# A change to a kernel

A Trainium2 kernel in Tile. Each change is traced through the code before it is run; then its result is given, and at the end why.

## The inputs

From the reference program:

~~~python
D_MODEL = 2048
BATCH = 1
SEQ = 512
DEPTH = 1
CONV_WIDTH = D_MODEL // 2
CONV_KERNEL = 31
ATTN_WIDTH = D_MODEL - CONV_WIDTH
N_HEADS = 16
HEAD_DIM = ATTN_WIDTH // N_HEADS
MIX_WIDTH = CONV_WIDTH + ATTN_WIDTH
DILATED_PATTERNS = ((128, 1), (512, 4), (2048, 16))
SPLITS = (CONV_WIDTH, CONV_WIDTH, CONV_WIDTH, ATTN_WIDTH, ATTN_WIDTH, ATTN_WIDTH, ATTN_WIDTH)
IN_WIDTH = sum(SPLITS)
SPLIT_POINTS = tuple(int(i) for i in np.cumsum(SPLITS)[:-1])
RMS_EPS = 1e-6
LN_EPS = 1e-5
MASK_VALUE = -1e30
kernel_name = "hybrid_conformer_conv_dilated_attn"
_drawn_inputs = setup_inputs
def setup_inputs(seed: int = 0) -> dict:
    key = jax.random.key(seed)
    ks = jax.random.split(key, 13)
    f32 = jnp.float32
    nrm = lambda k, shape, scale: jax.random.normal(k, shape, f32) * scale
    return {
        "x": nrm(ks[0], (BATCH, SEQ, D_MODEL), 1.0),
        "norm_g": 1.0 + nrm(ks[1], (DEPTH, D_MODEL), 0.02),
        "w_in": nrm(ks[2], (DEPTH, D_MODEL, IN_WIDTH), D_MODEL ** -0.5),
        "conv_w": nrm(ks[3], (DEPTH, CONV_KERNEL, CONV_WIDTH), CONV_KERNEL ** -0.5),
        "conv_b": nrm(ks[4], (DEPTH, CONV_WIDTH), 0.01),
        "conv_norm_g": 1.0 + nrm(ks[5], (DEPTH, CONV_WIDTH), 0.02),
        "conv_norm_b": nrm(ks[6], (DEPTH, CONV_WIDTH), 0.01),
        "conv_pw_w": nrm(ks[7], (DEPTH, CONV_WIDTH, CONV_WIDTH), CONV_WIDTH ** -0.5),
        "conv_pw_b": nrm(ks[8], (DEPTH, CONV_WIDTH), 0.01),
        "q_norm_g": 1.0 + nrm(ks[9], (DEPTH, HEAD_DIM), 0.02),
        "k_norm_g": 1.0 + nrm(ks[10], (DEPTH, HEAD_DIM), 0.02),
        "w_out": nrm(ks[11], (DEPTH, MIX_WIDTH, D_MODEL), MIX_WIDTH ** -0.5),
    }
def setup_inputs(seed=0):
    import zlib
    import numpy as np
    out = dict(_drawn_inputs(seed))
    spreads = {}
    factors = {'norm_g': 6.809,
     'conv_b': 36.335,
     'conv_norm_g': 33.959,
     'conv_norm_b': 64.0,
     'conv_pw_b': 52.396,
     'q_norm_g': 8.0,
     'k_norm_g': 8.0}
    for name, (base, spread) in spreads.items():
        noise = np.random.default_rng([zlib.crc32(name.encode()), seed]).standard_normal(out[name].shape)
        drawn = base * np.exp(spread * noise) if base else spread * noise
        out[name] = jnp.asarray(drawn.astype(out[name].dtype))
    for name, factor in factors.items():
        out[name] = (out[name] * factor).astype(out[name].dtype)
    return out
~~~

## The kernel

This version passes the check below. Parts that the changes do not touch are left out, as marked.

~~~python
import math
from contextlib import ExitStack
import numpy as np
import concourse.bass as bass
import concourse.tile as tile
from concourse import mybir
from concourse._compat import with_exitstack
F32 = mybir.dt.float32
R32 = mybir.dt.float32r
F16 = mybir.dt.float16
BF16 = mybir.dt.bfloat16
I32 = mybir.dt.int32
AF = mybir.ActivationFunctionType
OP = mybir.AluOpType
AX = mybir.AxisListType
P = 128
S = 512
D = 2048
C = 1024
KC = D // P
NT = S // P
TAPS = 31
DH = 64
RING = 8
PARTS = 4
FIRST = 2
SLOTS = 35
LP = 4
H = S // 2
WARM = 9
KU = 4
PERIOD = {0: 32, 1: 32}
PHASE = 2
START = 180
NORM_FROM = 37
PACE = 1230
RMS_EPS = 1e-6
LN_EPS = 1e-5
QK_SHIFT = 10
P_SHIFT = 14
V_SHIFT = 13
G_SHIFT = 8
TOP = 15
GROUPS = [("vg", 0), ("vg", 1), ("vg", 2), ("vg", 3), ("q", 0), ("k", 0), ("v", 0), ("bg", 0), ("q", 1), ("k", 1), ("v", 1),
          ("ag", 0), ("ag", 1), ("bg", 1), ("pw", 0), ("pw", 1)]
GROUPS += [(kind, g) for kind in ("wb", "wa") for g in range(4)]
OUT_K = {"wb": (2,), "wa": (3, 0, 1)}
SEVEN = (("vg", 3), ("q", 0), ("v", 0))
LAST_SEVEN = SEVEN[-1]
SUM_FROM = 58
SUM_STEP = 10
PACE_2 = 1480
MEASURE = 12
IN_W1 = [g for g in GROUPS if g[0] in ("vg", "q", "k", "v", "ag", "bg")]
def count_table():
    d = 384 + np.arange(P)[:, None] - np.arange(S)[None, :]
    n = np.zeros(d.shape)
    for window, step in ((128, 1), (512, 4), (2048, 16)):
        n += (d >= 0) & (d <= window) & (d % step == 0)
    return np.where(n > 0, np.log(np.maximum(n, 1.0)), -1e30).astype(np.float32)
class Weighed:
    def __init__(self, engine):
        self.engine, self.load = engine, 0.0
    def __getattr__(self, name):
        def call(out, src, *args, **kw):
            n = max(math.prod(a.shape[1:]) for a in (out, src) if hasattr(a, "shape"))
            self.load += (START if n >= H else START // 2) + n * 25 // 24
            return getattr(self.engine, name)(out, src, *args, **kw)
        return call
@with_exitstack
def layer(ctx: ExitStack, tc: tile.TileContext, xt, w1, w2, w3, g_in, conv_w, conv_b,
          ln_g, ln_b, pw_b, q_g, k_g, table, out):
    nc = tc.nc
    A, G, T = nc.scalar, nc.gpsimd, nc.tensor
    V = Weighed(nc.vector)
    pool = lambda name, bufs, **kw: ctx.enter_context(tc.tile_pool(name=name, bufs=bufs, **kw))
    PS = bass.MemoryType.PSUM
    const = pool("const", 1)
    raw_pool = pool("raw", RING)
    part_pool = pool("parts", PARTS)
    slots = pool("slots", SLOTS)
    tmp = pool("tmp", 4)
    small = pool("small", 4)
    wide = pool("wide", 8)
    att = pool("att", 4)
    lin_ps = pool("lin_ps", LP, space=PS)
    s_ps = pool("s_ps", 8 - LP, space=PS)
    ctx.enter_context(tc.manual_schedule())
    def slot(name):
        return slots.tile([P, S], F32, name=name, tag="slot")
    def wide_tile(name, shape, dt):
        return wide.tile(shape, dt, name=name, tag="wide")
    def temp(name, dt=F32, shape=None):
        return tmp.tile(shape or [P, S], dt, name=name, tag="tmp")
    def col(name, **kw):
        return small.tile([P, 1], F32, name=name, **kw)
    calendar = {}
    clock = [-1]
    def after(n, fn):
        calendar.setdefault(clock[0] + max(n, 1), []).append(fn)
    ones = const.tile([P, P], F32, name="ones")
    V.memset(ones, 1.0)
    ones16 = const.tile([P, P], BF16, name="ones16")
    V.memset(ones16, 1.0)
    gcol = const.tile([P, KC], F32, name="gcol")
    nc.scalar.dma_start(gcol, g_in)
    A.activation(small.tile([P, 1], F32, name="warm", bufs=1), ones[:, 0:1], AF.Copy)
    cw = const.tile([P, 8, TAPS], F32, name="cw")
    cb = const.tile([P, 8], F32, name="cb")
    lng = const.tile([P, 8], F32, name="lng")
    lnb = const.tile([P, 8], F32, name="lnb")
    pwb = const.tile([P, 8], F32, name="pwb")
    qg = const.tile([P, DH], F32, name="qg")
    kg = const.tile([P, DH], F32, name="kg")
    tab = const.tile([P, S], F32, name="tab")
    wz = const.tile([P, P], F16, name="wz")
    G.memset(wz, 0.0)
    wps = s_ps.tile([P, S], F32, name="ps_s")
    for _ in range(WARM):
        T.matmul(wps, wz, wz[:, None, :].to_broadcast([P, NT, P]), start=True, stop=True)
    half = const.tile([P, 1], F32, name="half")
    G.memset(half, -0.5)
    jp = temp("jp", I32, [P, P])
    G.iota(jp, pattern=[[1, P]], base=0, channel_multiplier=-1)
    ident = const.tile([P, P], F16, name="ident")
    V.tensor_scalar(ident, jp, 0.0, None, op0=OP.is_equal)
    def load_consts():
        for t, src in ((cw, conv_w), (cb, conv_b), (lng, ln_g), (lnb, ln_b), (pwb, pw_b), (tab, table)):
            nc.sync.dma_start(t, src)
        for t, src in ((qg, q_g), (kg, k_g)):
            nc.sync.dma_start(t, src.partition_broadcast(P))
    gmax = const.tile([P, 1], F32, name="gmax")
    ginv = const.tile([P, 1], F32, name="ginv")
    gp = qg
    sc = const.tile([P, 1], F32, name="sc")
    nsc = const.tile([P, 1], F32, name="nsc")
    def rsqrt(ap):
        G.tensor_tensor(ap, ap, half.to_broadcast(list(ap.shape)), op=OP.pow)
    def pow2_floor(ap):
        V.tensor_scalar(ap.bitcast(I32), ap.bitcast(I32), 0x7F800000, None, op0=OP.bitwise_and)
    def score_consts():
        V.tensor_mul(gp, qg, kg)
        V.tensor_reduce(gmax, gp, axis=AX.X, op=OP.max, apply_absolute_value=True)
        V.tensor_scalar(gmax, gmax, 1e-30, None, op0=OP.max)
        pow2_floor(gmax)
        V.reciprocal(ginv, gmax)
        V.tensor_scalar(gp, gp, ginv, None, op0=OP.mult)
        f = 2.0 ** (-2 * QK_SHIFT) * DH ** -0.5
        V.tensor_scalar(sc, gmax, f, None, op0=OP.mult)
        V.tensor_scalar(nsc, gmax, -f, None, op0=OP.mult)
        V.tensor_scalar(tab, tab, ginv, 1.0 / f, op0=OP.mult, op1=OP.mult)
    junk = const.tile([P, KU * S], mybir.dt.uint8, name="junk")
    def row_squares(src, acc, n, scale=1.0):
        with nc.allow_low_precision(reason="a bound"):
            A.activation(junk[:, :n], src, AF.Square, scale=scale, accum_out=acc)
    def bound(name, sums, done, top=TOP):
        bufs = 8 if name == "w" else 1
        scale = small.tile([P, 1], F32, name=f"{name}s", bufs=bufs)
        inv = small.tile([P, 1], F32, name=f"{name}i", bufs=bufs)
        n = sums.shape[-1]
        def sum_up():
            ps = s_ps.tile([P, S], F32, name="ps_s")
            T.matmul(ps[:, 0:n], ones16, sums, start=True, stop=True)
            V.tensor_reduce(scale, ps[:, 0:n], axis=AX.X, op=OP.add)
            G.tensor_scalar(scale, scale, 1e-30, 2.0 ** (-2 * top), op0=OP.max, op1=OP.mult)
            rsqrt(scale)
        def finish():
            pow2_floor(scale)
            V.reciprocal(inv, scale)
            done(scale, inv)
        after(2, sum_up)
        after(4, finish)
    gs = const.tile([P, KC], F32, name="gs")
    xinv = const.tile([P, 1], F32, name="xinv")
    def x_consts():
        gsq = small.tile([P, 1], BF16, name="gsq", bufs=1)
        row_squares(gcol, gsq, KC)
        def done(scale, inv):
            V.tensor_scalar(gs, gcol, scale, None, op0=OP.mult)
            V.tensor_copy(xinv, inv)
        after(2, lambda: bound("g", gsq, done, G_SHIFT))
    scales = {}
    def u_consts():
        usq = small.tile([P, 2], BF16, name="usq", bufs=1)
        row_squares(lng, usq[:, 0:1], 8, scale=33.0 * 2 ** 0.5)
        row_squares(lnb, usq[:, 1:2], 8, scale=2 ** 0.5)
        after(2, lambda: bound("u", usq, lambda s, i: scales.update(u=(s, i))))
    units = []
    for kind, g in GROUPS:
        if kind == "pw":
            units += [(w2, g, p, kind, g) for p in range(8 // KU)]
        elif kind in OUT_K:
# ... lines 193 to 201 left out
    def load(i, cuts=(0, KU)):
        if i < len(units):
            w, g, p = units[i][:3]
            raw[i] = raw_pool.tile([P, KU, S], F32, name="wf")
            for a, b in zip(cuts, cuts[1:]):
                load_part(i, a, b)
    def load_part(i, a, b):
        w, g, p = units[i][:3]
        nc.sync.dma_start(raw[i][:, a:b, :], w[g, :, p * KU + a:p * KU + b, :])
    def measure(i):
        if n_exact <= i < len(units):
# ... lines 213 to 215 left out
            if group not in sums:
                sums[group] = small.tile([P, len(mine)], BF16, name="wsum")
# ... lines 218 to 223 left out
    def exact_hi(n):
        i, k = divmod(n, KU)
        wt = parts[i, k] = part_pool.tile([P, 2, S], R32, name="wr", tag="part")
        A.activation(wt[:, 0], raw[i][:, k], AF.Copy)
    def exact_lo(n):
        i, k = divmod(n, KU)
        wt = parts[i, k]
        V.tensor_tensor(wt[:, 1], raw[i][:, k], wt[:, 0].bitcast(F32), op=OP.subtract)
        if k == KU - 1:
            raw.pop(i)
            load(i + RING)
            after(max(6, 32 - 3 * i - 5 * (8 - RING)), lambda: measure(i + RING))
    def split_hi(i):
        if i < n_plain:
            parts[i] = [part_pool.tile([P, KU, S], F16, name=n, tag="part") for n in ("wh", "wl")]
            A.activation(parts[i][0], raw[i], AF.Copy, scale=wscale[units[i][3:]][0])
    def of_next(i):
        return units[min(i + 4, len(units) - 1)][3:]
    def split_lo(i):
        if i < n_plain:
            wh, wl = parts[i]
            V.scalar_tensor_tensor(wl, raw.pop(i), wscale[units[i][3:]][0], wh, op0=OP.mult, op1=OP.subtract)
            load(i + RING)
            after(11 if of_next(i) in SEVEN else 9, lambda: measure(i + RING))
    def split16(src, scale, name):
        t = slots.tile([P, 2, S], F16, name=name, tag="slot")
        A.activation(t[:, 0, :], src, AF.Copy, scale=scale)
        after(1, lambda: V.scalar_tensor_tensor(t[:, 1, :], src, scale, t[:, 0, :], op0=OP.mult, op1=OP.subtract))
        return t[:, 0, :], t[:, 1, :]
    xr, xraw, x16 = {}, {}, {}
    xacc = slot("xacc")
    def fetch_x(k):
        xraw[k] = slot("x")
        nc.sync.dma_start(xraw[k], xt[k * P:(k + 1) * P, :])
    def split_x(k):
# ... lines 259 to 262 left out
        elif k < 8:
            t = att.tile([P, 2, S], R32, name="xr", tag="att")
            h, l = t[:, 0, :], t[:, 1, :]
        else:
            h, l = (slots.tile([P, S], R32, name=n, tag="slot") for n in ("hh", "hl"))
        g = gcol[:, k:k + 1]
        A.activation(h, x, AF.Copy, scale=g)
        V.scalar_tensor_tensor(l, x, g, h.bitcast(F32), op0=OP.mult, op1=OP.subtract)
        xr[k] = (h, l)
    def square_x(k):
        if k == 0:
            A.activation(xacc, xraw[k], AF.Square)
        else:
            t = temp("xsq")
            A.activation(t, xraw[k], AF.Square)
            V.tensor_tensor(xacc, xacc, t, op=OP.add)
    def norm_x(k):
        t = xn[k] = slot("xn")
        V.scalar_tensor_tensor(t, xraw.pop(k), gs[:, k:k + 1], rrow, op0=OP.mult, op1=OP.mult)
        n = slots.tile([P, 2, S], F16, name="x16", tag="slot")
        x16[k] = (n[:, 0, :], n[:, 1, :])
        after(1, lambda: A.activation(n[:, 0, :], t, AF.Copy))
        after(3, lambda: V.tensor_tensor(n[:, 1, :], t, n[:, 0, :], op=OP.subtract))
    xn, tx, tx_pair = {}, {}, []
    def sum_x(j):
# ... lines 288 to 291 left out
        if j % 2 == 0:
            tx_pair[:] = [p.tile([P, 2, 2, 2, H], F16, name="tx", tag=tag) for p, tag in ((wide, "wide"), (att, "att"))]
# ... lines 294 to 299 left out
        def high():
            for t, s in zip(to, (t12, t34)):
                A.activation(t[:, :, 0], both(s), AF.Copy)
        def low():
            for t, s in zip(to, (t12, t34)):
                V.tensor_tensor(t[:, :, 1], both(s), t[:, :, 0], op=OP.subtract)
        after(1, high)
        after(2, low)
    rstd = const.tile([P, NT], F32, name="rstd")
    rrow = slot("rrow")
    def token_rsqrt(acc, n, eps, c, row):
        pt = s_ps.tile([P, S], F32, name="ps_s")
# ... lines 312 to 315 left out
        rsqrt(c)
        yield
        diag = [temp("diag", R32) for _ in range(2)]
        for t in range(NT):
            h, l = (d[:, t * P:(t + 1) * P] for d in diag)
            V.tensor_scalar(h, ident, c[:, t:t + 1], None, op0=OP.mult)
            V.scalar_tensor_tensor(l, ident, c[:, t:t + 1], h.bitcast(F32), op0=OP.mult, op1=OP.subtract)
        yield
        ps = s_ps.tile([P, S], F32, name="ps_s")
        for i, d in enumerate(diag):
            T.matmul(ps, ones.bitcast(R32), d, start=i == 0, stop=i == 1)
        A.activation(row, ps, AF.Copy)
    def tri(ps, a, b, first, last, more=False):
        (ah, al), (bh, bl) = a, b
        T.matmul(ps, ah, bh, start=first, stop=False, skip_group_check=more)
        T.matmul(ps, ah, bl, start=False, stop=False, skip_group_check=more)
        T.matmul(ps, al, bh, start=False, stop=last, skip_group_check=more)
    u, cv, bg, ag = {}, {}, {}, {}
    vs = {}
    oscale, glu, escale, agw = {}, {}, {}, {}
    def evac_scale(group):
        if group not in escale:
            other = {"pw": "u", "wa": "yab", "wb": "yb0"}.get(group[0])
            e = escale[group] = small.tile([P, 1], F32, name="esc")
            G.tensor_tensor(e, wscale[group][1], scales[other][1] if other else xinv, op=OP.mult)
        return escale[group]
    def evac_vg(g, m, ps):
        i = 2 * g + m // 2
        if g == 0:
            t = u[i, m % 2] = temp("glu") if m % 2 == 0 else slot("u")
            A.activation(t, ps, AF.Copy)
            def finish():
                V.tensor_mul(t, t, u.pop((i, 0)))
                u[i] = u.pop((i, 1))
# ... lines 350 to 361 left out
        else:
            t = u[i] = slot("u")
            if g < FIRST:
                V.tensor_mul(t, ps, rrow)
# ... lines 366 to 368 left out
    def evac_gate(store, group, m, ps):
        if group == ("ag", 0):
            if m % 2 == 0:
                agw[m // 2] = wide_tile("ag2", [P, 2, S], F32)
            t = agw[m // 2][:, m % 2, :]
        else:
            t = slot("gate")
        A.activation(t, ps, AF.Silu, scale=evac_scale(group))
        store[4 * group[1] + m] = t
    by_block = lambda t: t.rearrange("p (b d) -> p b d", d=P)
    def turn_qk(to, t, src):
        nc.sync.dma_start(to[:, :, :, t * P:(t + 1) * P].rearrange("p d h t -> p (d h) t"),
                          src.rearrange("p d h t -> p (d h t)"), transpose=True)
    by_head = lambda t: t.rearrange("p (h d) -> p h d", d=DH)
    def norm_qk(store, z, sq, n, to):
        ss = small.tile([P, 8], F32, name="ss")
        got = {}
        def reduce():
            V.reduce_sum(ss, by_head(sq), axis=AX.X)
            f = 2.0 ** (-2 * QK_SHIFT)
            V.tensor_scalar(ss, ss, f / DH, f * RMS_EPS, op0=OP.mult, op1=OP.add)
            rsqrt(ss)
        def scale():
            V.tensor_mul(by_head(z), by_head(z), ss[:, :, None].to_broadcast([P, 8, DH]))
        def high():
            got["hl"] = temp("qhl", F16, [P, NT, 2, P])
            A.activation(got["hl"][:, :, 0], by_block(z), AF.Copy)
        def low():
            hl_t = got["hl"]
            V.tensor_tensor(hl_t[:, :, 1], by_block(z), hl_t[:, :, 0], op=OP.subtract)
            if store not in qk:
                qk[store] = [wide_tile("qk4", [P, 2, 2, S], F16) for _ in range(2)]
            to(qk[store], hl_t)
        for m, fn in zip(n, (reduce, scale, high, low)):
            after(m, fn)
    qk = {}
    def evac_qk(half_i, t, ps, is_k):
        r = evac_scale(("k" if is_k else "q", half_i))
        z = slot("z")
        sq = temp("sq")
        if is_k:
            V.scalar_tensor_tensor(by_head(z), by_head(ps), r, gp[:, None, :].to_broadcast([P, 8, DH]),
                                   op0=OP.mult, op1=OP.mult)
        else:
            A.activation(z, ps, AF.Copy, scale=r)
        A.activation(sq, ps, AF.Square, scale=r)
        n = [2, 6 + 4 * t, 7 + 4 * t, 9 + 4 * t]
        if is_k and ("v", half_i) in SEVEN:
            n = [4 + 5 * (t > 0), 10 + 2 * t + 2 * (t > 0), 11 + 2 * t + 2 * (t > 0), 13 + 2 * t + 2 * (t > 0)]
        norm_qk(("k" if is_k else "q", half_i), z, sq, n,
                lambda to, src: [turn_qk(to[x], t, src[:, 2 * x:2 * x + 2]) for x in range(2)])
    vscale = {}
    def begin_v(half_i):
        e = evac_scale(("v", half_i))
        osc = oscale[half_i] = small.tile([P, 1], F32, name="osc", bufs=2)
        G.tensor_scalar(osc, e, 2.0 ** (V_SHIFT - P_SHIFT), None, op0=OP.mult)
        vs[half_i] = [wide_tile("v2", [P, 2, 8, 2 * DH], F16) for _ in range(NT // 2)]
    def evac_v(half_i, t, ps):
        if t == 0:
            begin_v(half_i)
        to = vs[half_i][t // 2][:, t % 2]
        A.activation(to[:, :, :DH], by_head(ps), AF.Copy, scale=2.0 ** -V_SHIFT)
        after(2, lambda: V.scalar_tensor_tensor(to[:, :, DH:], by_head(ps), 2.0 ** -V_SHIFT, to[:, :, :DH],
                                                op0=OP.mult, op1=OP.subtract))
    u16 = {}
    def conv():
        for i0 in range(0, 8, 2):
            while i0 + 1 not in u:
                yield 1
            for i in (i0, i0 + 1):
                cv[i] = slot("cv")
                A.activation(cv[i], u[i], AF.Identity, scale=cw[:, i, TAPS - 1:TAPS], bias=cb[:, i:i + 1])
            yield 2
            for j in range(TAPS - 2, -1, -1):
                d = TAPS - 1 - j
                for i in (i0, i0 + 1):
                    V.scalar_tensor_tensor(cv[i][:, d:], u[i][:, :S - d], cw[:, i, j:j + 1], cv[i][:, d:],
                                           op0=OP.mult, op1=OP.add)
                    yield 0
            u.pop(i0), u.pop(i0 + 1)
            if i0 == 0:
                acc = slot("lnacc")
                V.tensor_add(acc, cv[0], cv[1])
            elif i0 < 6:
                for i in (i0, i0 + 1):
                    V.tensor_add(acc, acc, cv[i])
                    yield 0
        wait[1] = True
        for i in (6, 7):
            V.tensor_add(acc, acc, cv[i])
        yield 3
        while any(0 <= clock[0] - n < 8 for n in at_pair.values()):
            yield 1
        mean = s_ps.tile([P, S], F32, name="ps_s")
        T.matmul(mean, ones, acc, start=True, stop=True)
        yield 1
        mean_sb = temp("mean")
        A.activation(mean_sb, mean, AF.Copy, scale=1.0 / C)
        acc = None
        yield 2
        acc2 = slot("lnacc2")
        squares = []
        for i in range(8):
            V.tensor_sub(cv[i], cv[i], mean_sb)
            if len(squares) > 1:
                V.tensor_add(acc2, acc2, squares.pop(0))
            if i == 0:
                A.activation(acc2, cv[i], AF.Square)
            else:
                squares.append(temp("lnsq"))
                A.activation(squares[-1], cv[i], AF.Square)
            yield 1 + i % 2
        while squares:
            yield 1
            V.tensor_add(acc2, acc2, squares.pop(0))
        yield 4
        while any(0 <= clock[0] - n < 8 for n in at_pair.values()):
            yield 1
        c = small.tile([P, NT], F32, name="lncol")
        row = temp("lnrow")
        for _ in token_rsqrt(acc2, C, LN_EPS, c, row):
            yield 2
        yield 2
        for i in range(8 + 2):
            if i < 8:
                V.tensor_mul(cv[i], cv[i], row)
            if 1 <= i < 8 + 1:
                A.activation(cv[i - 1], cv[i - 1], AF.Silu, scale=lng[:, i - 1:i], bias=lnb[:, i - 1:i])
            yield 1
            if i >= 2:
                u16[i - 2] = split16(cv.pop(i - 2), scales["u"][0], "u16")
            yield 1
    ob, ysum = {}, {}
    yf = {"a": {}, "b0": {}, "b1": {}}
    y16 = {}
    WIDTH = [P * (i + 1) for i in range(NT)]
    FROM = [sum(WIDTH[:i]) for i in range(NT)]
    ALL = sum(WIDTH)
    def put_y(part, i, y):
        whole, n, at = ("b0", 4, i) if part == "b0" else ("ab", 12, i + 8 * (part == "b1"))
        if whole not in ysum:
            ysum[whole] = small.tile([P, n], BF16, name=f"ysum{whole}", bufs=1)
        row_squares(y, ysum[whole][:, at:at + 1], S)
        yf[part][i] = y
        if part == "b0" and len(yf[part]) == n:
            def done(s, v):
                scales["yb0"] = (s, v)
                for k in range(n):
                    after(1 + 2 * k, lambda k=k: y16.update({k + 8: split16(yf["b0"].pop(k), s, "y16")}))
            after(2, lambda: bound("yb0", ysum[whole], done))
        elif part != "b0":
            if part == "a" and i >= 4:
                after(1, lambda: y_sums("", yf["a"], i - 4, i))
            if part == "b1" and i >= 2:
                after(1, lambda: y_sums("c", yf["b1"], i - 2, i))
            if len(yf["a"]) + len(yf["b1"]) == n:
                after(2, lambda: bound("yab", ysum[whole], y_parts, TOP - 1))
    yt, tparts = {}, {}
    def y_sums(c, y, k, below):
        b11, b12 = (y[k][:, f:f + H] for f in (0, H))
        b21, b22 = (y[below][:, f:f + H] for f in (0, H))
        t12, t34 = slot("ysum"), slot("ysum")
        t1, t2, t3, t4 = t12[:, :H], t12[:, H:], t34[:, :H], t34[:, H:]
        V.tensor_sub(t1, b11, b12)
        V.tensor_sub(t3, b12, b22)
        def rest():
            V.tensor_add(t2, b22, t1)
            V.tensor_sub(t4, b21, t2)
# ... lines 537 to 539 left out
    def y_parts(s, v):
        scales["yab"] = (s, v)
        place = {}
        def block(name, k):
            with_ = {"b11": "t4", "b21": "t1", "t3": "t2", "t4c": "t3c", "t2c": "t1c"}.get(name)
            if name == "b22":
                if k % 2 == 0:
                    place["b22", k // 2] = slots.tile([P, 2, 2, H], F16, name="y16", tag="slot")
                t = place["b22", k // 2][:, k % 2]
            elif with_:
                place[with_, k] = slots.tile([P, 2, 2, H], F16, name="y16", tag="slot")
# ... lines 551 to 554 left out
            tparts[name, k] = (t[:, 0], t[:, 1])
            A.activation(t[:, 0], src, AF.Copy, scale=s)
            after(1, lambda: V.scalar_tensor_tensor(t[:, 1], src, s, t[:, 0], op0=OP.mult, op1=OP.subtract))
        def plain(k):
            t = slots.tile([P, 2, S], F16, name="y16", tag="slot")
            src = yf["b1"].pop(k)
            y16[12 + k] = (t[:, 0], t[:, 1])
            for b, f in ((1, 0), (2, H)):
                if k >= 2 or b == 1:
                    tparts[f"b{k // 2 + 1}{b}c", k % 2] = (t[:, 0, f:f + H], t[:, 1, f:f + H])
            A.activation(t[:, 0], src, AF.Copy, scale=s)
            after(1, lambda: V.scalar_tensor_tensor(t[:, 1], src, s, t[:, 0], op0=OP.mult, op1=OP.subtract))
# ... lines 567 to 571 left out
    def gate_o(i):
        if i in ob and i in bg:
            y = bg.pop(i)
            V.scalar_tensor_tensor(y, ob.pop(i), oscale[i // 4], y, op0=OP.mult, op1=OP.mult)
            put_y(f"b{i // 4}", i % 4, y)
    def two_heads(pair):
        hf, p4 = divmod(pair, 4)
        halves = (slice(0, DH), slice(DH, P))
        st = [small.tile([P, 4 * NT], F32, name=f"st{a}") for a in range(2)]
        top, neg, total, root = ([t[:, j * NT:(j + 1) * NT] for t in st] for j in range(4))
        x = [att.tile([P, ALL], F32, name="sx", tag="att") for _ in range(2)]
        got = {}
        def scores(tiles):
            ps = {}
            for group in tiles:
                for a in range(2):
                    bank = s_ps.tile([P, S], F32, name="ps_s")
# ... lines 589 to 598 left out
            for i in order:
                w = WIDTH[i]
                for a in range(2):
                    V.tensor_tensor_reduce(x[a][:, FROM[i]:FROM[i] + w], ps[i, a], tab[:, S - w:], scale=1.0, scalar=-3e38,
                                           op0=OP.add, op1=OP.max, accum_out=top[a][:, i:i + 1])
        def shift(a):
            V.tensor_scalar(neg[a], top[a], nsc, None, op0=OP.mult)
        def exps(a, i):
            xi = x[a][:, FROM[i]:FROM[i] + WIDTH[i]]
            A.activation(xi, xi, AF.Exp, scale=sc, bias=neg[a][:, i:i + 1], accum_out=total[a][:, i:i + 1])
        def roots(a):
            V.tensor_scalar(total[a], total[a], 2.0 ** -P_SHIFT, None, op0=OP.mult)
            V.reciprocal(root[a], total[a])
        def high(a, i):
            if i == 0:
                got["p", a] = att.tile([P, 2 * ALL], F16, name="hl", tag="att")
            xi = x[a][:, FROM[i]:FROM[i] + WIDTH[i]]
            hi, r = got["p", a][:, FROM[i]:FROM[i] + WIDTH[i]], root[a][:, i:i + 1]
            A.activation(hi, xi, AF.Copy, scale=r)
        def low(a, i):
            hi, lo = (got["p", a][:, f + FROM[i]:f + FROM[i] + WIDTH[i]] for f in (0, ALL))
            V.scalar_tensor_tensor(lo, x[a][:, FROM[i]:FROM[i] + WIDTH[i]], root[a][:, i:i + 1], hi,
                                   op0=OP.mult, op1=OP.subtract)
        def turn(a):
            got["t", a] = att.tile([P, 2 * ALL // P, P], F16, name="pt", tag="att")
            nc.sync.dma_start(got["t", a], got["p", a], transpose=True)
        def values():
            got["o"] = po = s_ps.tile([P, S], F32, name="ps_o", tag="ps_s")
            for i in range(NT):
                for j in range(i + 1):
                    for n, (vp, pp) in enumerate(((0, 0), (1, 0), (0, 1))):
                        for a, rows in enumerate(halves):
                            T.matmul(po[rows, i * P:(i + 1) * P],
                                     vs[hf][j // 2][:, j % 2, 2 * p4 + a, vp * DH:(vp + 1) * DH],
                                     got["t", a][:, pp * (ALL // P) + FROM[i] // P + j, :],
                                     start=j == n == 0, stop=j == i and n == 2)
        def put():
            if pair in bg:
                ob[pair] = got["o"]
            else:
                ob[pair] = slot("opair")
                A.activation(ob[pair], got["o"], AF.Copy)
            gate_o(pair)
        plan = [(0, lambda: scores(((3,),))), (3, lambda: scores(((0, 2), (1,))))]
# ... lines 643 to 650 left out
    def end_pair(pair):
        for fn in to_come.pop(pair, ()):
            fn()
    def attention(hf):
        start = max(clock[0] + 28, max(at_pair.values(), default=0) + PERIOD[0])
        start += (PHASE - start) % 8
        for p4 in range(4):
            at_pair[4 * hf + p4] = start + p4 * PERIOD[hf]
            def begin(pair=4 * hf + p4):
                end_pair(pair - 1)
                plan, values, put = two_heads(pair)
                to_come[pair] = values, put
                for n, fn in plan:
                    if n == 0:
                        fn()
                    else:
                        after(n, fn)
                after(PERIOD[hf], lambda: end_pair(pair))
            after(at_pair[4 * hf + p4] - clock[0], begin)
    def evac(group, m, ps):
        kind, g = group
        i = 4 * g + m
        if kind == "vg":
            evac_vg(g, m, ps)
        elif kind == "bg":
            evac_gate(bg, group, m, ps)
            after(1, lambda: gate_o(i))
        elif kind == "ag":
            evac_gate(ag, group, m, ps)
        elif kind in "qk":
            evac_qk(g, m, ps, kind == "k")
        elif kind == "v":
            evac_v(g, m, ps)
        elif kind == "pw":
            t = temp("ya")
            V.tensor_scalar(t, ps, evac_scale(group), pwb[:, i:i + 1], op0=OP.mult, op1=OP.add)
            y = ag.pop(i)
            def gate():
                V.tensor_mul(y, y, t)
                put_y("a", i, y)
            after(1, gate)
        elif kind == "wb":
            r = res[i // 2][:, i % 2]
            V.scalar_tensor_tensor(r, ps, evac_scale(group), r, op0=OP.mult, op1=OP.add)
    res = {}
    rows_of = lambda t, j: t[2 * j * P:2 * (j + 1) * P].rearrange("(m p) t -> p m t", p=P)
    def fetch_res(j):
        if j < 6:
            res[j] = wide_tile("res", [P, 2, S], F32)
        else:
            res[j] = att.tile([P, 2, S], F32, name="res", tag="att")
        nc.sync.dma_start(res[j], rows_of(xt, j))
    convolution = conv()
    wait = [0, False]
    def run_conv():
        pace = PACE_2 if 0 < min(at_pair.values(), default=0) <= clock[0] else PACE
        V.load = min(max(V.load - pace, -pace), 4 * pace)
        wait[0] -= 1
        while (V.load < 0 or wait[1]) and wait[0] <= 0:
            n = next(convolution, 1)
            if n:
                wait[0] = n
    banks = {}
    def exact_matmuls(n):
        s, second = divmod(n, 2)
        i, kk = divmod(s, KU)
        k = s % KC
        group = units[i][3:]
        wt, xk = parts[i, kk], xr[k]
        terms = [(m, a, b) for a, b in ((0, 0), (0, 1), (1, 0)) for m in range(4)]
        if s and k in (0, KC - 1):
            terms = sorted(terms)
        for m, a, b in terms[6 * second:][:6]:
            if k == 0 and a == b == 0:
                banks[group, m] = lin_ps.tile([P, S], F32, name="ps_l")
            T.matmul(banks[group, m], wt[:, a, m * P:(m + 1) * P], xk[b], start=k == 0 and a == b == 0,
                     stop=k == KC - 1 and a == 1)
            if k == KC - 1 and a == 1:
                evac(group, m, banks.pop((group, m)))
    def slot_matmuls(i, m, half_i):
        kind, g = group = units[i][3:]
        first_u, last_u = i == of_group[group][0], i == of_group[group][-1]
        if first_u and half_i == 0:
            banks[group, m] = lin_ps.tile([P, S], F32, name="ps_l")
        ps = banks[group, m]
        ms = slice(m * P, (m + 1) * P)
        wh, wl = parts[i]
        for kk in range(2):
            wk = 2 * half_i + kk
            k = units[i][2] * KU + wk
            act = (u16 if kind == "pw" else y16 if kind in OUT_K else x16)[k]
            first, last = first_u and half_i == kk == 0, last_u and half_i == kk == 1
            if kind in ("q", "k", "v"):
                tri(ps, (act[0][:, ms], act[1][:, ms]), (wh[:, wk, :], wl[:, wk, :]), first, last)
            else:
                tri(ps, (wh[:, wk, ms], wl[:, wk, ms]), act, first, last)
        if last_u and half_i == 1:
            return lambda: evac(group, m, banks.pop((group, m)))
    LENGTH = (22, 21, 21, 21)
    BEGIN = [8 * n_plain + sum(LENGTH[:g]) for g in range(5)]
    SUMS = {"s3": ("a11", "a21"), "s2": ("a21", "a22"), "s4": ("a22", "a12")}
    PLACE = {"s1": "a11", "s3": "a21", "s2": "a22", "s4": "a12"}
    wparts, plain_w, last, negative = {}, [], [], {}
    split = [set() for _ in range(4)]
    def seven_parts(g):
        if g == 4:
            return []
        of = of_group["wa", g]
        def block(name):
            b = PLACE.get(name[:2] if name[0] == "s" else "", name[:3])
            t = raw[of[0]][:, 2 * (b[2] == "2"):][:, :2] if name[-1] == "c" else raw[of[1 if b[2] == "1" else 2]]
            return t[:, :, H * (b[1] == "2"):][:, :, :H]
        def add(name):
            c = name[2:]
            if name[:2] == "s1":
                V.tensor_tensor(block("a11" + c), block("a22" + c), block("a11" + c), op=OP.subtract)
            elif c and g == 2:
                x, to = SUMS[name[:2]]
                V.tensor_tensor(block(to + c), block(to + c), block(x + c), op=OP.add)
            else:
                x, to = SUMS[name[:2]]
                nc.gpsimd.dma_start(block(to + c), block(x + c), accum_op=OP.add)
        done = split[g]
        def hi(name):
            if name[-1] == "c":
                t = slots.tile([P, 2, 2, H], F16, name="wsc", tag="slot")
            else:
                t = part_pool.tile([P, 2, KU, H], F16, name="ws", tag="part")
            wparts[g, name] = t
            A.activation(t[:, 0], block(name), AF.Copy, scale=wscale["wa", g][0])
        def lo(name):
            t = wparts[g, name]
            V.scalar_tensor_tensor(t[:, 1], block(name), wscale["wa", g][0], t[:, 0], op0=OP.mult, op1=OP.subtract)
            done.add(name)
            if done >= {"s1", "s3"} and of[1] in raw:
                free(of[1])
            if done >= {"s2", "s4"} and of[2] in raw:
                free(of[2])
            if done >= {"s1c", "s2c", "s3c", "s4c"}:
                free(of[0])
        def free(i):
            raw.pop(i)
            if i + RING < len(units):
                load(i + RING)
                after(9, lambda: measure(i + RING))
        def plain_hi():
            if not plain_w:
                plain_w.extend(att.tile([P, KU, S], F16, name=n, tag="att") for n in ("wh", "wl"))
            A.activation(plain_w[0], raw[of[0]], AF.Copy, scale=wscale["wa", g][0])
        def plain_lo():
            V.scalar_tensor_tensor(plain_w[1], raw[of[0]], wscale["wa", g][0], plain_w[0], op0=OP.mult, op1=OP.subtract)
            free(of[0])
        if g == 0:
            adds = [(3, "s1", add), (4, "s4", add), (-2, "s2", add), (-8, "s3", add)]
            begin = {"a11": -6, "a22": -4, "a12": 0, "s1": 5, "s3": 8, "s2": 12, "s4": 16}
        else:
            adds = [(5, "s1", add), (6, "s1c", add), (-1, "s4", add), (0, "s4c", add), (-3, "s2", add), (-2, "s2c", add),
                    (-16, "s3", add), (-15, "s3c", add)]
            begin = {"a11": -6, "a22": -4, "a12": -2, "s3": 0, "s2": 4, "s1": 7, "s4": 10}
        plan = []
# ... lines 811 to 815 left out
    def both_scales(g):
        if g not in negative:
            e = evac_scale(("wa", g))
            ne = small.tile([P, 1], F32, name="nesc")
            G.tensor_scalar(ne, e, -1.0, None, op0=OP.mult)
            negative[g] = e, ne
        return negative[g]
    def seven_products(g):
        e, ne = both_scales(g)
        bank = lambda pool, name: pool.tile([P, 2, H], F32, name=name, tag=name)
# ... lines 826 to 835 left out
        def spot(name, m):
            if name not in ps:
                pool, tag = (s_ps, "ps_s") if name in ("x", "z") + ("p6",) * (g > 0) else (lin_ps, "ps_l")
                ps[name] = [pool.tile([P, 2, H], F32, name=tag, tag=tag) for _ in range(3 if (g, name) == (3, "z") else 1)]
            if len(ps[name]) == 1:
                return ((ps[name][0][:, m], slice(0, H)),)
            return tuple((t[:, 0, :to - f], slice(f, to)) for t, (mt, f, to) in zip(ps[name], LAST_3) if mt == m)
# ... lines 843 to 857 left out
        def into(block, name, scale=e):
            V.scalar_tensor_tensor(r[block], ps[name][0], scale, r[block], op0=OP.mult, op1=OP.add)
        def add(block, t, op=OP.add):
            V.tensor_tensor(r[block], r[block], t, op=op)
        def store(block, m=slice(0, 2), f=0, to=H, queue=nc.sync):
            a, b = (int(c) - 1 for c in block)
            queue.dma_start(rows_of(out, 2 * g + a)[:, m, b * H + f:b * H + to], r[block][:, m, f:to])
        def alone():
            s = got["s"] = temp("p1", shape=[P, 2, H])
            A.activation(s, ps["p1"][0], AF.Copy, scale=e)
        def less(t, name, minus):
            V.scalar_tensor_tensor(t, ps[name][0], e, minus, op0=OP.mult, op1=OP.subtract)
        def both():
            q = got["s"]
            less(q, "p6", q)
            h = temp("p67", shape=[P, 2, H])
            V.scalar_tensor_tensor(h, ps["p7"][0], e, q, op0=OP.mult, op1=OP.add)
            add("12", q, OP.subtract)
            for block in ("22", "21"):
                add(block, h)
                if g == 0 or block == "21":
                    store(block)
        def end(m, f, to, queue=nc.sync):
            for t, tokens in spot("z", m):
                if tokens.start == f and tokens.stop == to:
                    o = r["12"][:, m, tokens]
                    V.scalar_tensor_tensor(o, t, e, o, op0=OP.mult, op1=OP.add)
            store("12", slice(m, m + 1), f, to, queue)
        def final():
            into("12", "z")
            store("12")
# ... lines 889 to 910 left out
    IN_SUMS = {"s1": ("a22", "a21"), "s2": ("a21", "a11"), "s4": ("a11", "a12")}
    IN_PLACE = {"s1": "a21", "s2": "a11", "s3": "a21", "s4": "a12"}
    ORDER = (("A", "a11", "b11"), ("C", "a12", "b21"), ("B", "s1", "t1"), ("A", "s2", "t2"), ("D", "a22", "t4"),
             ("A", "s3", "t3"), ("B", "s4", "b22"))
    def input_products(i0):
        kind, g = group = units[i0][3:]
# ... lines 917 to 919 left out
        def block(name, pair):
            b = IN_PLACE.get(name, name)
            return raw[i0 + 2 * pair + (b[2] == "2")][:, :, H * (b[1] == "2"):][:, :, :H]
        def add(name, pair):
            if name == "s3":
                V.tensor_tensor(block("a21", pair), block("a11", pair), block("a22", pair), op=OP.subtract)
            else:
                x, to = IN_SUMS[name]
                nc.gpsimd.dma_start(block(to, pair), block(x, pair), accum_op=OP.add)
        def hi(name, pair):
            t = weights[name, pair] = part_pool.tile([P, 2, KU, H], F16, name="ws", tag="part")
            A.activation(t[:, 0], block(name, pair), AF.Copy, scale=wscale[group][0])
        def lo(name, pair):
            t = weights[name, pair]
            V.scalar_tensor_tensor(t[:, 1], block(name, pair), wscale[group][0], t[:, 0], op0=OP.mult, op1=OP.subtract)
            done.add((name, pair))
            for j in range(4):
                mine = ("s4", "a22") if j % 2 else ("s2", "s3")
                if all((n, j // 2) in done for n in mine) and all(m in free for m in range(j)) and j not in free:
                    free.add(j)
                    raw.pop(i0 + j)
                    load(i0 + j + RING)
                    after(MEASURE + (0, -1, 2, 3)[j], lambda j=j: measure(i0 + j + RING))
        def x_part(name, pair, k):
            if name[0] == "t":
                n = int(name[1]) - 1
                t = tx[4 * pair + k][n // 2][:, n % 2]
                return t[:, 0], t[:, 1]
            f = H * (name[2] == "2")
            return [t[:, f:f + H] for t in x16[8 * pair + 4 * (name[1] == "2") + k]]
        def product(n, pair, m):
            to, w, x = ORDER[n]
            if to not in bank:
                bank[to] = lin_ps.tile([P, 2, H], F32, name="ps_l", tag="ps_l")
# ... lines 954 to 962 left out
        def scales_of():
            if kind == "v":
                e.update(p=2.0 ** -V_SHIFT, n=-2.0 ** -V_SHIFT)
                return
            p = evac_scale(group)
            n = small.tile([P, 1], F32, name="nesc")
            G.tensor_scalar(n, p, -1.0, None, op0=OP.mult)
            e.update(p=p, n=n)
        flat = lambda name: bank[name].rearrange("p m t -> p (m t)")
        def copy(to, name, by="p"):
            got[to] = slot("cb")
            A.activation(got[to], flat(name), AF.Copy, scale=e[by])
        def joint(to, name, other, by="p"):
            got[to] = got.pop(other)
            V.scalar_tensor_tensor(got[to], flat(name), e[by], got[to], op0=OP.mult, op1=OP.add)
            bank.pop(name)
        def fourth():
            p5 = got.pop("p5")
            got["22"] = got.pop("nw")
            V.tensor_tensor(got["22"], got["22"], p5, op=OP.subtract)
        count = [0]
        def out(name):
# ... lines 985 to 989 left out
            if kind == "vg":
                i = 2 * g + x
                A.activation(pair[:, 0], pair[:, 0], AF.Sigmoid)
                if i not in u_part:
                    u_part[i] = slot("u")
                def mul():
                    V.tensor_mul(u_part[i][:, z * H:(z + 1) * H], pair[:, 1], pair[:, 0])
                    halves[i] = halves.get(i, 0) + 1
                    if halves[i] == 2:
                        u[i] = u_part.pop(i)
                after(1, mul)
            elif kind == "v":
# ... lines 1002 to 1004 left out
                src = t.rearrange("p (m h d) -> p m h d", m=2, d=DH)
                A.activation(to[:, :, :, :DH], src, AF.Copy)
                after(2, lambda: V.tensor_tensor(to[:, :, :, DH:], src, to[:, :, :, :DH], op=OP.subtract))
            else:
                sq = temp("sq")
                A.activation(sq, t, AF.Square)
                if kind == "k":
                    V.tensor_mul(by_head(t), by_head(t), gp[:, None, :].to_broadcast([P, 8, DH]))
                def to(store, src):
                    for m in range(2):
                        turn_qk(store[x], 2 * z + m, src[:, 2 * m:2 * m + 2])
# ... lines 1016 to 1021 left out
        if group == LAST_SEVEN:
            plan.append((28, tx.clear))
        plan += [(n, lambda name=name, pair=pair: add(name, pair))
                 for n, name, pair in ((-8, "s1", 0), (-7, "s1", 1), (-1, "s2", 0), (0, "s2", 1),
                                       (8, "s3", 0), (10, "s3", 1), (8, "s4", 0), (9, "s4", 1))]
# ... lines 1027 to 1031 left out
                    def matmuls(n=n, pair=pair, m=m):
                        product(n, pair, m)
# ... lines 1034 to 1036 left out
    for i in range(4):
        raw[i] = raw_pool.tile([P, KU, S], F32, name="wf")
# ... lines 1039 to 1049 left out
        exact_hi(n)
        exact_lo(n)
        split_x(n)
    exact_hi(2)
    exact_lo(2)
    square_x(0)
    def startup(n):
        s, second = divmod(n, 2)
        todo = []
        if not second:
            if s + 3 < KU * n_exact:
                todo += [lambda: exact_hi(s + 3), lambda: exact_lo(s + 3)]
            if s + 2 < KC:
                todo.append(lambda: split_x(s + 2))
        if n == 0:
            for k in range(1, KC):
                after(4 + (k - 1) * 26 // 14, lambda k=k: square_x(k))
            for n in range(KC):
                after(NORM_FROM + n * (70 - NORM_FROM) // KC, lambda k=n // 2 + 4 * (n // 8) + 4 * (n % 2): norm_x(k))
            for j in range(8):
                after(SUM_FROM + SUM_STEP * j // 2, lambda j=j: sum_x(j))
            g = token_rsqrt(xacc, D, RMS_EPS, rstd, rrow)
            for m in (32, 33, 36):
                after(m, lambda: next(g, None))
            for m, fn in ((21, x_consts), (40, score_consts), (37, u_consts)):
                after(m, fn)
            after(8 * n_exact - 4, lambda: split_hi(n_exact))
            after(8 * n_exact - 3, lambda: split_lo(n_exact))
        return todo
    ahead, later = {}, []
    def due_now():
        return [fn for n in sorted(n for n in calendar if n <= clock[0]) for fn in calendar.pop(n)]
    for i in range(n_plain):
        kind, g = group = units[i][3:]
        if group in SEVEN:
            if i == of_group[group][0]:
                plan = ahead.pop(i) + later
                later = []
                n_next = i + 4
                if units[n_next][3:] in SEVEN:
                    ahead[n_next] = input_products(n_next)
                    plan += [(n + 28, fn) for n, fn in ahead[n_next] if n < 0]
                else:
                    plan = [(24, lambda: split_hi(n_next)), (25, lambda: split_lo(n_next))] + plan
                for n in range(28):
                    clock[0] = 8 * i + n + n // 7
                    for fn in due_now():
                        fn()
                    first = [fn for k, fn in plan if k == n]
                    for fn in first[:]:
                        if fn.__name__ != "matmuls":
                            fn()
                    run_conv()
                    for fn in first:
                        if fn.__name__ == "matmuls":
                            fn()
                later = [(n - 28, fn) for n, fn in plan if n >= 28]
                if units[n_next][3:] not in SEVEN:
                    for n, fn in later:
                        after(8 * n_next + n - clock[0], fn)
                    later = []
                if kind == "k":
                    attention(g)
            continue
        exact = i < n_exact
        if exact:
            order = [(None, None)] * 8
        else:
            order = [(m, hf) for m in range(4) for hf in range(2)]
            extra = [[] for _ in range(8)]
            if i == n_plain - 1:
                for n, fn in seven_parts(0):
                    if n < 0:
                        extra[n].append(fn)
            if i + 1 < len(units) and units[i + 1][3:] in SEVEN:
                ahead[i + 1] = input_products(i + 1)
                for n, fn in ahead[i + 1]:
                    if n < 0:
                        extra[n].append(fn)
            else:
                extra[0].append(lambda: split_hi(i + 1))
                extra[2].append(lambda: split_lo(i + 1))
            if i + 1 < len(units) and units[i + 1][3] == "wb":
                for m in range(2):
                    extra[4 * m].append(lambda m=m: fetch_res(2 * units[i + 1][4] + m))
        if kind == "pw":
            need = KU * units[i][2] + KU - 1
            while need not in u16:
                next(convolution)
        for n, (m, hf) in enumerate(order):
            clock[0] = 8 * i + n
            if exact:
                extra = {n: startup(clock[0])}
            due = due_now()
            for fn in extra[n] + due if exact else due + extra[n]:
                fn()
            run_conv()
            done = exact_matmuls(clock[0]) if exact else slot_matmuls(i, m, hf)
            if done:
                done()
        if kind == "k" and i == of_group[group][-1]:
            attention(g)
    for g in range(4):
        plan = seven_parts(g) + [(n + LENGTH[g], fn) for n, fn in seven_parts(g + 1)] + seven_products(g)
        for n in range(LENGTH[g]):
            clock[0] = BEGIN[g] + n
            if n == 15 and g < 3:
                both_scales(g + 1)
            for fn in calendar.pop(clock[0], []):
                fn()
            for k, fn in plan:
                if k == n:
                    fn()
    for fn in last:
        fn()
    assert not calendar
_INS = ["xt", "w1", "w2", "w3", "g_in", "conv_w", "conv_b", "ln_g", "ln_b", "pw_b", "q_g", "k_g", "table"]
def kernel(x, norm_g, w_in, conv_w, conv_b, conv_norm_g, conv_norm_b, conv_pw_w, conv_pw_b,
           q_norm_g, k_norm_g, w_out):
    import concourse.bacc as bacc
    from concourse.bass_utils import run_bass_kernel_spmd
    c = np.ascontiguousarray
    cols = lambda v, n: c(np.asarray(v).reshape(n, P).T)
# ... lines 1173 to 1180 left out
    of = {"q": q, "k": k, "v": v, "ag": a_gate, "bg": b_gate}
# ... lines 1182 to 1184 left out
    arrays = {
# ... lines 1186 to 1189 left out
        "g_in": cols(norm_g, KC),
        "conv_w": c(np.asarray(conv_w)[0].reshape(TAPS, 8, P).transpose(2, 1, 0)),
        "conv_b": cols(conv_b, 8),
        "ln_g": cols(conv_norm_g, 8),
# ... lines 1194 to 1200 left out
    args = [nc.dram_tensor(f"{n}_dram", arrays[n].shape, F32, kind="ExternalInput").ap() for n in _INS]
    args.append(nc.dram_tensor("out_dram", (D, S), F32, kind="ExternalOutput").ap())
# ... lines 1203 to 1207 left out
~~~

## The check

Each version is built for the chip and then run in the instruction-level simulator with its race detector on. The run must end, and the outputs must be finite and agree with the reference within bounds. A version can fail by a data race, a semaphore race, a deadlock, NaN or inf, wrong values, a read of memory that it has not written, or a refusal by the build. The simulator fills memory that was never written with NaN and refuses most reads of bytes that still belong to an earlier tile. Tile gives a tile its slot at its first write; tiles of one tag take their slots in the order in which the code first writes them, while other ready work may be reordered; a deadlock over slots is found when the kernel is built. The race detector takes semaphore waits and drains, with what follows from them, as order. Queue order serves between TensorE's matmuls and transposes, except in the row-tile case below; on another engine it does not order a compute instruction's write after an earlier compute instruction's read, whatever the distance. It also counts as data races, when nothing orders them, two engines on one PSUM bank and 32-partition quadrant, reads included; two matmuls from different row tiles of one tiling mode into one bank and quadrant; and two Pool instructions in which different Q7 cores both read or both write the same 16 partitions, the cores being counted from each operand's start partition. A wait on an engine's compute instruction covers its earlier compute instructions. Most reads of SBUF or PSUM bytes last written under another tensor's name are refused, padding included.

## Change 1, to the kernel above

~~~diff
--- before.py
+++ after.py
@@ -33,6 +33,10 @@
 PHASE = 2
 START = 180
 NORM_FROM = 37
+STAGED = (2, 4, 6)
+BY_SUMS = 8
+STEP = 3
+STAGE_FROM = 100
 PACE = 1230
 RMS_EPS = 1e-6
 LN_EPS = 1e-5
@@ -431,16 +435,38 @@
         after(2, lambda: V.scalar_tensor_tensor(to[:, :, DH:], by_head(ps), 2.0 ** -V_SHIFT, to[:, :, :DH],
                                                 op0=OP.mult, op1=OP.subtract))
     u16 = {}
+    staged = {}
+    def begin_cv(i):
+        cv[i] = slot("cv")
+        A.activation(cv[i], u[i], AF.Identity, scale=cw[:, i, TAPS - 1:TAPS], bias=cb[:, i:i + 1])
+    def stage(i0):
+        for i in (i0, i0 + 1):
+            begin_cv(i)
+        yield STEP
+        for d in range(1, BY_SUMS + 1):
+            for i in (i0, i0 + 1):
+                t = slot("tap")
+                A.activation(t[:, d:], u[i][:, :S - d], AF.Copy, scale=cw[:, i, TAPS - 1 - d:TAPS - d])
+                after(1, lambda: nc.gpsimd.dma_start(cv[i][:, d:], t[:, d:], accum_op=OP.add))
+                yield STEP
+        staged[i0] = clock[0] + 8
+    def stages():
+        for i0 in STAGED:
+            while i0 + 1 not in u:
+                yield 1
+            yield from stage(i0)
     def conv():
         for i0 in range(0, 8, 2):
             while i0 + 1 not in u:
                 yield 1
-            for i in (i0, i0 + 1):
-                cv[i] = slot("cv")
-                A.activation(cv[i], u[i], AF.Identity, scale=cw[:, i, TAPS - 1:TAPS], bias=cb[:, i:i + 1])
-            yield 2
-            for j in range(TAPS - 2, -1, -1):
-                d = TAPS - 1 - j
+            if i0 not in STAGED:
+                for i in (i0, i0 + 1):
+                    begin_cv(i)
+                yield 2
+            while i0 in STAGED and clock[0] < staged.get(i0, 10 ** 9):
+                yield 1
+            for d in range(1 + (i0 in STAGED) * BY_SUMS, TAPS):
+                j = TAPS - 1 - d
                 for i in (i0, i0 + 1):
                     V.scalar_tensor_tensor(cv[i][:, d:], u[i][:, :S - d], cw[:, i, j:j + 1], cv[i][:, d:],
                                            op0=OP.mult, op1=OP.add)
@@ -700,9 +726,11 @@
         else:
             res[j] = att.tile([P, 2, S], F32, name="res", tag="att")
         nc.sync.dma_start(res[j], rows_of(xt, j))
-    convolution = conv()
-    wait = [0, False]
+    convolution, by_sums = conv(), stages()
+    wait = [0, False, STAGE_FROM]
     def run_conv():
+        if clock[0] >= wait[2]:
+            wait[2] = clock[0] + next(by_sums, 10 ** 9)
         pace = PACE_2 if 0 < min(at_pair.values(), default=0) <= clock[0] else PACE
         V.load = min(max(V.load - pace, -pace), 4 * pace)
         wait[0] -= 1
~~~

### Trace

1. The diff, hunk by hunk.
- Constants: `STAGED = (2, 4, 6)`, `BY_SUMS = 8`, `STEP = 3`, `STAGE_FROM = 100`.
- New `begin_cv`, `stage` and `stages`: `cv` slots, a new tile `tap` of tag "slot", ScalarE copies, and accumulating DMAs on the Pool queue into `cv[i][:, d:]`.
- `conv()`: staged pairs skip their own `begin_cv` and wait on `staged`; the tap loop now counts `d` upwards from 1 or from 9.
- `run_conv`: a second generator `by_sums`, resumed when `clock[0] >= wait[2]`.

2. Are all 31 taps still covered once? The old loop had j = 29..0 with d = 30 - j, so d = 1..30. An unstaged pair runs `range(1, 31)` with `j = 30 - d`, the same order. A staged pair does d = 1..8 in `stage`, with column `TAPS - 1 - d` = 29..22, and d = 9..30 in `conv`, with j = 21..0. Tap 30 is in `begin_cv` with the bias. 1 + 8 + 22 = 31, and each weight column appears once.

3. Do shapes fit? At d = 1, `t[:, 1:]` is 511 columns from `u[i][:, :511]`; at d = 8, 504 from `:504`. The DMA adds `t[:, d:]` to `cv[i][:, d:]`, equal shapes, all F32. Columns 0..d-1 of `t` are never written, but the DMA starts at d, so no unwritten byte is read. The whole of `cv[i]` is written by the Identity activation before the first sum.

4. Does the late-bound lambda see the wrong `t`, `i` or `d`? `after(1, lambda: ...)` captures the generator's variables, which change only when it resumes. At clock c it yields 3, so `wait[2]` = c + 3. The lambda is in the calendar for c + 1. In the plain loop `due_now()` runs before `run_conv()`, so it fires at c + 1 and the generator moves at c + 3. In the seven-product loop `clock[0] = 8 * i + n + n // 7` jumps, for instance from offset 6 to 8: `due_now` takes every `n <= clock[0]`, so the lambda fires at 8 and resumption comes at 9. At offset 30 the next clock is 32, again due before resumption at 33. The binding holds.

5. And the last trip? At d = 8, i = i0 + 1 the yield of 3 follows the `after`; the lambda has fired before `staged[i0] = clock[0] + 8`. The next pair runs in a fresh frame of `stage`. So all sums are emitted before `conv` emits its first DVE tap, which Tile then sees as a later access to the same `cv` tile.

6. Are the accumulating DMAs ordered? The Trainium skill's DMA page warns that an accumulate reads its destination and writes later, that nothing holds the bytes between, and that the earlier DMA's semaphore must be waited on. Two successive sums into `cv[i]` overlap on columns d+1..511, a write after a write. Tile tracks these by tile history and generates the waits, for DMAs as well. ScalarE's write of `cv`, the Pool sums and VectorE's taps therefore form a chain with waits. Within one DMA each destination element is named once.

7. Is the operation legal? The same page ties accumulation to SWDGE issued from GpSimd; `nc.gpsimd.dma_start(..., accum_op=OP.add)` is that, F32 to F32, with no cast and no PSUM. ScalarE reads SBUF `u` with a `[P, 1]` scale from `cw`, which is legal. No PSUM bank is touched by the new code.

8. Who writes `u[i]` before the stage reads it? `stages` waits for `i0 + 1 in u`. Pairs 2 and 4 come from vg 1 and 2; pair 6 is set only when `halves[i] == 2` in a seven group. If `u[7]` can exist before `u[6]`, `begin_cv(6)` would fail. Four-unit groups of 32 ticks put all of vg 3 done around tick 130. Stage 2 takes 3 + 16·3 = 51 ticks from about 100, stage 4 runs to about 202, so stage 6 begins long after both. `u.pop` in `conv` follows `staged`, so no tap loses its source.

9. Can `conv` spin? `while need not in u16: next(convolution)` does not advance the clock; if it met the `staged` wait it would never end. Stage 6 ends near 253 and `staged[6]` is about 261. The pw groups start near 448, so that wait is over by then.

10. Can the 35 slots run out? The taps' slots are short: allocated at c, last read emitted at c + 1, next allocated at c + 3, so one is live in program order. The `cv` pairs come earlier than before.
- About 130 to 146, with pair 0 unfinished: 16 `x16`, 8 `u`, 4 `cv`, 1 tap = 29, plus q 0 copies.
- About 155 to 200: 16 `x16`, 6 `u`, 6 `cv`, `lnacc`, 1 tap = 30, plus about 4 `cb` or `z` tiles = 34.
- About 205 to 250: 16, 4 `u`, 8 `cv`, `lnacc`, 1 tap = 30, plus around 4 `z` or `cb`.
- About 251 to 261: 2 `u` if pair 4 is finished, so 28, plus 4 bg gates.

11. These sums are near 35 but below it. The number of simultaneous `cb` tiles sits partly in `input_products`, whose lines are left out, and the pace of `conv` depends on `V.load`. So the total is an estimate. A shortage that earlier code releases only delays; one needing later code on the same engine would be a slot deadlock at build. Nothing printed pushes the count past 35.

12. What of the later peak, with gates and `u16`? Three pairs now need 44 rather than 60 DVE taps each, so the convolution's DVE work shrinks by 48 instructions. Its `u` slots are then not expected to be held later there.

13. The sum order of taps does not change from the old one, in fp32; no precision drops, since `t` is F32.

14. Neighbouring Pool work: `rsqrt` and `evac_scale` share the Pool queue with the new DMAs. A DMA waiting there for its ScalarE copy delays them, but the copy is earlier in emission order and does not wait for them, except through slots.

15. Forecast: the riskiest new access is the chain of accumulating DMAs into `cv[i][:, d:]`, closed by Tile's waits on one tile and by the `staged` line. The remaining doubt is a slot deadlock at 35 slots. The change is expected to pass.

Verdict before the run: it passes the check (chance of passing: 71 in 100).

### Result

The version deadlocked.

~~~text
DeadlockException: Deadlock detected!
Tile z_3966 (needed by I-3968, InstActivation from kernel.py::417) is waiting for a slot of tag 'slot' of pool 'slots' (bufs=35); all of that tag's slots are held by cv_1215, cv_1217, cv_1398, cv_1400, cv_2224, cv_2226, cv_2890, cv_2892, gate_3481, gate_3505, gate_3526, gate_3549, lnacc_3164, u_1280, u_1326, u_1482, u_1751, x16_1002, x16_1025, x16_642, x16_669, x16_704, x16_732, x16_754, x16_774, x16_797, x16_817, x16_841, x16_866, x16_890, x16_916, x16_940, x16_967, z_3918, z_3944.
Tile ps_l_4128 (needed by I-4129, InstMatmult from kernel.py::334) is waiting for a slot of tag 'ps_l' (without tag= or offset=, a tile's tag is its name) of pool 'lin_ps' (bufs=4); all of that tag's slots are held by ps_l_3675, ps_l_3716, ps_l_4004, ps_l_4111.
If the tiles on a line above must be live at the same time, raise bufs= for their tag or give some of them another tag.
  line 1231, in kernel: with tile.TileContext(nc) as tc:
~~~

## Trying a fix

The first line lists 35 holders of `slot`: 16 `x16`, 8 `cv`, 4 `u`, 4 `gate`, `lnacc`, 2 `z`. The second, about `ps_l_4128`, likely follows, as the stuck activation of `z_3966` reads a linear bank. Four `u` mean that `conv` is in pair 4. Projection q1 makes four `z` at clocks 281, 283, 285 and 287; the first is last read near 290. So four coexist, and 33 + 4 = 37. In the old loop `cv` plus `u` is always 10 once all `u` exist: 16 + 10 + 4 + 1 + 4 = 35. The 6 in `STAGED` creates its `cv` pair near 202 and adds two. A repair can keep pair 6 unopened until pair 4 releases its `u`. Staging it only then would stall `conv` some 59 ticks; pairs 2 and 4 stay staged.

~~~diff
--- before.py
+++ after.py
@@ -34,5 +34,5 @@
 START = 180
 NORM_FROM = 37
-STAGED = (2, 4, 6)
+STAGED = (2, 4)
 BY_SUMS = 8
 STEP = 3
~~~

While pair 4 is in progress there are now 6 `cv` and 4 `u`, so the four `z` of q1 bring the total to exactly 35, and those of k1 meet the same count. Staging 2 and 4 ahead costs slots only earlier, where the failing build already got through with more. No margin remains at the peak, and the accumulating DMAs have not yet met the race detector. Pair 6 again takes all 60 VectorE taps, in the old order. Chance of passing: 77 in 100.

The patched version passed the check.

The run confirms that with `STAGED = (2, 4)` the kernel builds and meets the check; it was not run on a chip. The patch cures the fault but gives up the staged sums of pair 6: 16 additions return to VectorE. "`cv` plus `u` is always 10" is false: after a pair's `u.pop`, until the next `begin_cv`, and after pair 6, the sum is 8. Before pair 6 was opened, near tick 202, the failing build held as many slots as the patched one, not more. The exact 35 was not measured, for q1 or for k1; by k1 pair 4 may already be done. No other place needs mending.

## Why change 1 failed

The case is decided by live tiles against `bufs`: tiles of one tag that must be live together may not outnumber its slots, which the message and the check's text both give. The slots awaited here could be freed only by code written after the blocked activation: the first `z` still needs its `high` on ScalarE.

Before the change, `cv[i] = slot("cv")` stood inside `conv`, after the previous pair's `u.pop(i0), u.pop(i0 + 1)`. The `cv` of a new pair thus took the place of two released `u`. `stage` breaks that exchange, since `begin_cv` runs while the earlier pairs still hold theirs. For pairs 2 and 4 the surplus is likely gone by the crowded ticks; for pair 6 it was not. The fit therefore still depends on how far `conv` has come by then.

On a chip. The build stops while the instructions are being ordered, so no program exists and nothing reaches a chip.

The trace in hindsight. Steps 10 and 11 went wrong. Step 10 wrote for ticks 251 to 261 "2 `u` if pair 4 is finished"; the holders show that pair 4 was likely unfinished even later. It also assumed `lnacc` by about tick 155; the message numbers lnacc_3164 after cv_2890, so pair 0 likely ended only after pair 6 had been begun. The 6 `u` of the window from 155, and the 4 `u` of the window from 205 at least at its start, were then likely too few as well.

The windows also stopped too early, before the last unit of ("q", 1) at ticks 280 to 287. Step 10's own third window without its tap, 16 + 4 + 8 + 1 = 29, with four gates and four `z` added, already gives 37.

Step 11's "Nothing printed pushes the count past 35" is therefore false. It did name the right failure, a slot deadlock needing later code, without following it.

To carry over. When a change allocates a shared-tag tile earlier than its consumer needs it, add up the tag's live tiles wherever many are held between the new place of the allocation and its old one, taking the slower progress of the consumer, and compare with `bufs`.
